# A change to a kernel

A Trainium2 kernel in Tile. Each change is traced through the code before it is run; then its result is given, and at the end why.

## The inputs

From the reference program:

~~~python
D_MODEL = 1024
BATCH = 1
SEQ = 512
DEPTH = 2
GRID_W = 64
Q_BLOCK = 128
ROPE_THETA = 10000.0
EPS = 1e-6
GQA_HEADS = 8
GQA_KV_HEADS = 2
GQA_GROUP = GQA_HEADS // GQA_KV_HEADS
GQA_HEAD_DIM = 64
GQA_WIDTH = GQA_HEADS * GQA_HEAD_DIM
GQA_KV_WIDTH = GQA_KV_HEADS * GQA_HEAD_DIM
MLA_HEADS = 8
MLA_Q_RANK = 256
MLA_KV_RANK = 128
MLA_NOPE_DIM = 64
MLA_ROPE_DIM = 32
MLA_V_DIM = 64
MLA_QK_DIM = MLA_NOPE_DIM + MLA_ROPE_DIM
MLA_WIDTH = MLA_HEADS * MLA_V_DIM
MIX_WIDTH = GQA_WIDTH + MLA_WIDTH
IN_SIZES = (GQA_WIDTH, GQA_KV_WIDTH, GQA_KV_WIDTH, MLA_Q_RANK, MLA_KV_RANK + MLA_ROPE_DIM)
IN_WIDTH = sum(IN_SIZES)
IN_OFFSETS = tuple(int(v) for v in np.cumsum(IN_SIZES)[:-1])
MEM_TOKENS = 256
MEM_HEADS = 4
MEM_HEAD_DIM = 128
MEM_WIDTH = MEM_HEADS * MEM_HEAD_DIM
N_EXPERTS = 16
EXPERT_FF = 512
EC_CAPACITY_FACTOR = 2
kernel_name = "hybrid_gqa_mla_memxattn_ecmoe_encoder"
_drawn_inputs = setup_inputs
def setup_inputs(seed: int = 0) -> dict:
    key = jax.random.key(seed)
    ks = iter(jax.random.split(key, 32))
    L = DEPTH
    def w(shape, fan_in):
        return jax.random.normal(next(ks), shape, jnp.float32) * fan_in ** -0.5
    def gain(shape):
        return 1.0 + 0.02 * jax.random.normal(next(ks), shape, jnp.float32)
    return {
        "x": jax.random.normal(next(ks), (BATCH, SEQ, D_MODEL), jnp.float32),
        "mem": jax.random.normal(next(ks), (BATCH, MEM_TOKENS, D_MODEL), jnp.float32),
        "ln_mix": gain((L, D_MODEL)),
        "w_in": w((L, D_MODEL, IN_WIDTH), D_MODEL),
        "gqa_q_norm": gain((L, GQA_HEAD_DIM)),
        "gqa_k_norm": gain((L, GQA_HEAD_DIM)),
        "mla_q_norm": gain((L, MLA_Q_RANK)),
        "mla_kv_norm": gain((L, MLA_KV_RANK)),
        "w_q_b": w((L, MLA_Q_RANK, MLA_HEADS * MLA_QK_DIM), MLA_Q_RANK),
        "w_kv_b": w((L, MLA_KV_RANK, MLA_HEADS * (MLA_NOPE_DIM + MLA_V_DIM)), MLA_KV_RANK),
        "out_norm_gqa": gain((L, GQA_WIDTH)),
        "out_norm_mla": gain((L, MLA_WIDTH)),
        "w_o": w((L, MIX_WIDTH, D_MODEL), MIX_WIDTH),
        "ln_mem": gain((L, D_MODEL)),
        "ln_mem_kv": gain((L, D_MODEL)),
        "w_mem_q": w((L, D_MODEL, MEM_WIDTH), D_MODEL),
        "w_mem_kv": w((L, D_MODEL, 2 * MEM_WIDTH), D_MODEL),
        "w_mem_o": w((L, MEM_WIDTH, D_MODEL), MEM_WIDTH),
        "ln_ffn": gain((L, D_MODEL)),
        "w_router": w((L, D_MODEL, N_EXPERTS), D_MODEL),
        "w_gate": w((L, N_EXPERTS, D_MODEL, EXPERT_FF), D_MODEL),
        "w_up": w((L, N_EXPERTS, D_MODEL, EXPERT_FF), D_MODEL),
        "w_down": w((L, N_EXPERTS, EXPERT_FF, D_MODEL), EXPERT_FF),
        "ln_final": gain((D_MODEL,)),
    }
def setup_inputs(seed=0):
    import zlib
    import numpy as np
    out = dict(_drawn_inputs(seed))
    spreads = {}
    factors = {'gqa_q_norm': 4.102,
     'gqa_k_norm': 3.811,
     'mla_q_norm': 3.646,
     'out_norm_gqa': 3.047,
     'out_norm_mla': 3.247,
     'ln_mem': 8.0,
     'ln_mem_kv': 8.0,
     'ln_ffn': 3.802,
     'ln_final': 2.922}
    for name, (base, spread) in spreads.items():
        noise = np.random.default_rng([zlib.crc32(name.encode()), seed]).standard_normal(out[name].shape)
        drawn = base * np.exp(spread * noise) if base else spread * noise
        out[name] = __import__('jax').numpy.asarray(drawn.astype(out[name].dtype))
    for name, factor in factors.items():
        out[name] = (out[name] * factor).astype(out[name].dtype)
    return out
~~~

## The kernel

This version passes the check below. Parts that the changes do not touch are left out, as marked.

~~~python
from contextlib import ExitStack
import numpy as np
import concourse.bass as bass
import concourse.tile as tile
from concourse import mybir
from concourse._compat import with_exitstack
F32 = mybir.dt.float32
F32R = mybir.dt.float32r
AF = mybir.ActivationFunctionType
ALU = mybir.AluOpType
AX = mybir.AxisListType
PSUM = bass.MemoryType.PSUM
P = 128
D = 1024
S = 512
L = 2
NB = S // P
ND = D // P
EPS = 1e-6
NE = 16
CAP = 64
FF = 512
EW_KEEP = 2
EW_A = 21
EW_B = 8
NK0 = 1
AFTER = 11
WARM_FROM = (8, 4)
WARM = 3
WARM_T = (1, 3)
XA = (2, 4)
MT = 6
MEM_EARLY = [0, 0, 2, 2]
OUT_EARLY = 3
KEEP_A = 2
KEEP_B = 1
RT = 3
MN = 7
MS = 10
FL_A = 1
P_BUFS = 5
B4 = 11
LA = 4
FO_SPLIT = 4
W_PRIO = 20
PT_M, PT_U, PT_N = 4, (1,3), 64
POOL_M, POOL_U, POOL_N = 2, (1,), 64
EVAC_A = [(0, 1), (0, 3), (1, 1), (1, 3)]
EVAC = [(0, 1), (0, 3), (1, 1), (1, 3)]
EARLY = [(2, 2), (3, 0), (3, 2)]
@with_exitstack
def kernel_body(ctx: ExitStack, tc: tile.TileContext, a: dict, out: bass.AP):
    nc = tc.nc
    const = ctx.enter_context(tc.tile_pool(name="const", bufs=1))
    ew = ctx.enter_context(tc.tile_pool(name="ew", bufs=EW_KEEP))
    kt = ctx.enter_context(tc.tile_pool(name="kt", bufs=1))
    ps = ctx.enter_context(tc.tile_pool(name="ps", bufs=8, space=PSUM))
    uid = [0]
    def nm(s):
        uid[0] += 1
        return f"{s}_{uid[0]}"
    def bank():
        return ps.tile([P, 512], F32, tag="ps", name=nm("ps"))
    x = const.tile([P, NB, D], F32, name="x")
    ident = const.tile([P, P], F32, name="ident")
    nc.scalar.dma_start(ident, a["ident"])
    gains = const.tile([P, L, 43], F32, name="gains")
    nc.scalar.dma_start(gains, a["gains"])
    xd = a["x"].rearrange("(b p) d -> p b d", p=P)
    def load_x(i):
        nc.sync.dma_start(x[:, :, i * 256:i * 256 + 256], xd[:, :, i * 256:i * 256 + 256])
    mhalf = const.tile([P, 16], F32, name="mhalf")
    nc.gpsimd.memset(mhalf, -0.5)
    ones = const.tile([P, 1], F32, name="ones")
    nc.gpsimd.memset(ones, 1.0)
    iota = const.tile([P, CAP], F32, name="iota")
    fold = const.tile([P, NE], F32, name="fold")
    ident_r = const.tile([P, P], F32R, name="ident_r")
    def late_constants():
        nc.sync.dma_start(iota, a["iota"])
        nc.sync.dma_start(fold, a["fold"])
        nc.vector.tensor_copy(ident_r, ident)
    G_MIX, G_MEM, G_MKV, G_FFN, G_CQ, G_CKV, G_OG, G_OM = 0, 8, 16, 24, 32, 34, 35, 39
    def gain(l, base, i):
        return gains[:, l, base + i:base + i + 1]
    def rstd(pool, ss, n, width, tag="rs", eps=EPS):
        v = pool.tile([P, n], F32, tag=tag + "v", name=nm("var"), bufs=2)
        nc.vector.tensor_scalar(v, ss, 1.0 / width, eps, op0=ALU.mult, op1=ALU.add)
        r = pool.tile([P, n], F32, tag=tag, name=nm("rstd"), bufs=2)
        nc.gpsimd.tensor_tensor(out=r, in0=v, in1=mhalf[:, :n], op=ALU.pow)
        return r
    def split(dst_hi, dst_lo, src, scale=1.0):
        if isinstance(scale, float) and scale == 1.0:
            i = nc.scalar.copy(dst_hi, src)
            nc.vector.tensor_tensor(out=dst_lo, in0=src, in1=dst_hi.bitcast(F32), op=ALU.subtract)
        else:
            i = nc.scalar.activation(dst_hi, src, AF.Copy, scale=scale)
            nc.vector.scalar_tensor_tensor(out=dst_lo, in0=src, scalar=scale, in1=dst_hi.bitcast(F32),
                                           op0=ALU.mult, op1=ALU.subtract)
        return i
    class Weights:
        def __init__(self, pool, chunks):
            self.pool, self.chunks, self.made, self.dma, self.i = pool, chunks, [], [], 0
        def make(self, ahead):
            while len(self.made) < min(self.i + ahead, len(self.chunks)):
                src, nk, n = self.chunks[len(self.made)]
                raw = self.pool.tile([P, 2, 512], F32, tag="raw", name=nm("raw"), bufs=3)
                hi = self.pool.tile([P, 2, 512], F32R, tag="whi", name=nm("whi"), bufs=2)
                lo = self.pool.tile([P, 2, 512], F32R, tag="wlo", name=nm("wlo"), bufs=2)
                self.dma.append(nc.sync.dma_start(raw[:, :nk, :n], src))
                with tc.high_priority(offset=W_PRIO):
                    split(hi[:, :nk, :n], lo[:, :nk, :n], raw[:, :nk, :n])
                self.made.append((hi, lo))
        def get(self):
            self.make(2)
            self.i += 1
            return self.made[self.i - 1]
    def mm3(o, lh, ll, rh, rl, start, stop):
        nc.tensor.matmul(o, lh, rh, start=start, stop=False)
        nc.tensor.matmul(o, ll, rh, start=False, stop=False)
        nc.tensor.matmul(o, lh, rl, start=False, stop=stop)
    def square_sum(pool, junk, ss, src, n, scale=1.0):
        j = pool.tile([P, 512], mybir.dt.bfloat16, tag="junk", name=nm("junk"), bufs=1) if junk is None else junk
        nc.scalar.activation(j[:, :n], src, AF.Square, scale=scale, accum_out=ss)
    class Norm:
        def __init__(self, src):
            self.src = src
            self.ss = const.tile([P, NB, 2], F32, tag="nss", name=nm("nss"), bufs=3)
            self.v = const.tile([P, NB], F32, tag="nv", name=nm("nv"), bufs=3)
            self.r = const.tile([P, NB], F32, tag="nr", name=nm("nr"), bufs=3)
        def half(self, b, n, pool, junk=None):
            square_sum(pool, junk, self.ss[:, b, n:n + 1], self.src(b)[:, n * 512:(n + 1) * 512], 512)
        def rstd(self, b):
            ss, v = self.ss[:, b, :], self.v[:, b:b + 1]
            nc.vector.tensor_scalar(v, ss[:, 0:1], 1.0 / D, EPS, op0=ALU.mult, op1=ALU.add)
            nc.vector.scalar_tensor_tensor(out=v, in0=ss[:, 1:2], scalar=1.0 / D, in1=v, op0=ALU.mult, op1=ALU.add)
            nc.gpsimd.tensor_tensor(out=self.r[:, b:b + 1], in0=v, in1=mhalf[:, :1], op=ALU.pow)
            return self.r[:, b:b + 1]
        def apply(self, b, dst):
            nc.vector.tensor_scalar(dst, self.src(b), self.rstd(b), None, op0=ALU.mult)
    def x_norm():
        return Norm(lambda b: x[:, b, :])
    def softmax_exp(pool, s, n, groups=1, scale=None):
        m = pool.tile([P, groups], F32, tag="smm", name=nm("smm"), bufs=6)
        nc.vector.tensor_reduce(out=m, in_=s.rearrange("p (g n) -> p g n", g=groups), axis=AX.X, op=ALU.max, negate=True)
        if scale is not None:
            nc.vector.tensor_scalar(m, m, scale, None, op0=ALU.mult)
        p = pool.tile([P, 512], F32, tag="P", name=nm("P"), bufs=P_BUFS)
        z = pool.tile([P, groups], F32, tag="smz", name=nm("smz"), bufs=6)
        for g in range(groups):
            nc.scalar.activation(p[:, g * n:(g + 1) * n], s[:, g * n:(g + 1) * n], AF.Exp,
                                 bias=m[:, g:g + 1], scale=1.0 if scale is None else scale,
                                 accum_out=z[:, g:g + 1])
        return p, z
    def softmax_div(pool, p, z, n, groups=1, pool_engine=False):
        rz = pool.tile([P, groups], F32, tag="smr", name=nm("smr"), bufs=6)
        nc.vector.reciprocal(out=rz, in_=z)
        if pool_engine:
            nc.gpsimd.tensor_tensor(out=p, in0=p, in1=rz.broadcast_to([P, n]), op=ALU.mult)
            return
        for g in range(groups):
            pg = p[:, g * n:(g + 1) * n]
            nc.vector.tensor_scalar(pg, pg, rz[:, g:g + 1], None, op0=ALU.mult)
    ahead = {}
    ks2 = [[2 * i, 2 * i + 1] for i in range(4)]
    for l in range(L):
        core_s, mix_s = ExitStack(), ExitStack()
        cp = core_s.enter_context(tc.tile_pool(name=f"core{l}", bufs=1, reuse_waits="tile"))
        ap = mix_s.enter_context(tc.tile_pool(name=f"mix{l}", bufs=1, reuse_waits="tile"))
        def b4(shape, dt, n):
            return cp.tile(shape, dt, tag="b4", name=nm(n), bufs=B4)
        chunks = []
        for w, n in (("w_in_a", 384), ("w_in_b", 384), ("w_in_c", 416)):
            chunks += [(a[w][l, i], 2, n) for i in range(4)]
        chunks += [(a["w_q_b"][l, g], 2, 384) for g in range(2)]
        for g in range(2):
            chunks += [(a["w_o"][l, g, n, i], 2, 512) for n in range(2) for i in range(2)]
        for w in ("w_mem_k", "w_mem_v", "w_mem_q")[l:]:
            chunks += [(a[w][l, i], 2, 512) for i in range(4)]
        chunks += [(a["w_mem_o"][l, n, i], 2, 512) for n in range(2) for i in range(2)]
        W = Weights(cp, chunks)
        def gemm_tok(his, los, ks, n, post=()):
            acc = [bank() for _ in range(NB)]
            nk = sum(len(k) for k in ks)
            for ci, kk in enumerate(ks):
                wh, wl = W.get()
                for b in range(NB):
                    bs = slice(b * P, (b + 1) * P)
                    for j, k in enumerate(kk):
                        mm3(acc[b][:, :n], his[k][:, bs], los[k][:, bs], wh[:, j, :n], wl[:, j, :n], k == 0, k == nk - 1)
                    if (ci, b) in post:
                        post[ci, b]()
            return acc
        def transposed(xn, nblk, base, kper, also=None, lazy=False):
            his, los = [], []
            def more():
                th = b4([P, kper, nblk * P], F32R, "hTh")
                tl = b4([P, kper, nblk * P], F32R, "hTl")
                for i in range(kper):
                    d = len(his)
                    pt = bank()
                    for b in range(nblk):
                        nc.tensor.transpose(pt[:, b * P:(b + 1) * P], xn(b)[:, d * P:(d + 1) * P], ident)
                    split(th[:, i, :], tl[:, i, :], pt[:, :nblk * P], gain(l, base, d))
                    if also is not None:
                        also(d, pt[:, :nblk * P])
                    his.append(th[:, i, :])
                    los.append(tl[:, i, :])
            if lazy:
                return his, los, more
            while len(his) < ND:
                more()
            return his, los
        def x_transposed(base, lazy=False):
            return transposed(lambda b: x[:, b, :], NB, base, 2, lazy=lazy)
        his, los, more = x_transposed(G_MIX, lazy=True)
        for i in range(2):
            if l == 0:
                load_x(i)
            W.make(i + 1)
        if l == 0:
            load_x(2)
            load_x(3)
        for i in range(XA[l]):
            more()
        mix_norm, ev = x_norm(), ap.tile([P, NB], F32, tag="ev", name=nm("ev"))
        def mix_rstd():
            for b in range(NB):
                for n in range(2):
                    mix_norm.half(b, n, cp)
                mix_norm.rstd(b)
            nc.vector.tensor_scalar(ev, mix_norm.v, EPS, None, op0=ALU.mult)
        tabs = {}
        qkg = ap.tile([P, 128], F32, tag="qkg", name=nm("qkg"))
        rope_m = ap.tile([P, 2, NB, 32], F32, tag="rope_m", name=nm("rope_m"))
        def rope_tables():
            if l == 0:
                late_constants()
            nc.sync.dma_start(qkg, a["qkg"][:, l])
            nc.sync.dma_start(rope_m, a["rope_m"])
            rope_g = ap.tile([P, 2, NB, 64], F32, tag="rope", name=nm("rope_g"))
            nc.sync.dma_start(rope_g, a["rope_g"])
            for nme, goff, sc in (("q", 0, 0.125), ("k", 64, 1.0)):
                g1 = ap.tile([P, 64], F32, tag="g1" + nme, name=nm("g1"))
                nc.gpsimd.tensor_scalar(g1, qkg[:, goff:goff + 64], sc, None, op0=ALU.mult)
                tcos = ap.tile([P, NB, 64], F32, tag="tc" + nme, name=nm("tc"))
                tsin = ap.tile([P, NB, 64], F32, tag="ts" + nme, name=nm("ts"))
                nc.gpsimd.tensor_tensor(out=tcos, in0=rope_g[:, 0], in1=g1.unsqueeze(1).broadcast_to([P, NB, 64]),
                                        op=ALU.mult)
                for hf in range(2):
# ... lines 251 to 255 left out
        qk = ap.tile([P, NB, 768], F32, tag="u12", name=nm("qk"))
        vg = ap.tile([P, NB, 128], F32, tag="vg", name=nm("vg"))
        cq = ap.tile([P, NB, 416], F32, tag="cq", name=nm("cq"))
        def rope_heads(pt, b, dst, nh, tab):
            w = nh * 64
            pt = pt[:, :w]
            j = ap.tile([P, 384], F32, tag="rsq", name=nm("rsq"))
            nc.scalar.square(j[:, :w], pt)
            ss = ap.tile([P, 8], F32, tag="rss", name=nm("rss"), bufs=2)
# ... lines 265 to 269 left out
            t1 = ap.tile([P, 384], F32, tag="rt1", name=nm("rt1"), bufs=RT)
            t1v = t1[:, :w].rearrange("p (h d) -> p h d", d=64)
            nc.vector.tensor_tensor(out=t1v, in0=pv, in1=tcos[:, b:b + 1, :].broadcast_to([P, nh, 64]), op=ALU.mult)
            t2 = ap.tile([P, 384], F32, tag="rt2", name=nm("rt2"), bufs=2)
# ... lines 274 to 280 left out
            def scale():
                for d in dst:
                    nc.vector.tensor_tensor(out=d, in0=t1v, in1=r.unsqueeze(2).broadcast_to([P, nh, 64]), op=ALU.mult)
            late.append(scale)
        late = []
        def flush(keep):
            while len(late) > keep:
                late.pop(0)()
        def q_cols(b, h0, nh):
            return [qk[:, b, h0 * 64:(h0 + nh) * 64].rearrange("p (h d) -> p h d", d=64)]
# ... lines 291 to 293 left out
        def evac_a(b):
            kc = qk[:, b, 512:768].rearrange("p (h r d) -> p h r d", h=2, r=2)
            rope_heads(acc_a[b][:, 0:128], b, [kc[:, :, r, :] for r in range(2)], 2, tabs["k"])
            rope_heads(acc_a[b][:, 256:384], b, q_cols(b, 0, 2), 2, tabs["q"])
            flush(KEEP_A)
            nc.scalar.activation(vg[:, b, :], acc_a[b][:, 128:256], AF.Copy, scale=mix_norm.r[:, b:b + 1])
# ... lines 300 to 304 left out
        def evac_b(b):
            rope_heads(acc_b[b], b, q_cols(b, 2, 6), 6, tabs["q"])
            flush(KEEP_B if b < NB - 1 else 0)
        class Unit:
            pass
        def stage_a(u):
            u.p, u.z = softmax_exp(cp, u.pair.score(u.r, u.qb), S)
        def stage_a2(u):
            softmax_div(cp, u.p, u.z, S, pool_engine=u.i % POOL_M in POOL_U and u.i < POOL_N)
        def stage_b(u):
            if u.w % 4 == 0:
                u.pair.pt = [b4([P, NB, 256], F32, "PT") for _ in range(2)]
            u.pt = u.pair.pt
            pt = bank()
            for tb in range(NB):
                nc.tensor.transpose(pt[:, tb * P:(tb + 1) * P], u.p[:, tb * P:(tb + 1) * P], ident)
            qs = slice(u.qb % 2 * P, u.qb % 2 * P + P)
            copy = nc.vector.tensor_copy if u.i % PT_M in PT_U and u.i < PT_N else nc.scalar.copy
            copy(u.pt[u.r][:, :, qs], pt.rearrange("p (t q) -> p t q", t=NB))
        def stage_c(u):
# ... lines 325 to 336 left out
        class Group:
            def __init__(self, gbase, norm=None):
                self.gbase, self.norm, self.h, self.l, self.sq = gbase, norm, [], [], None
            def add(self, o):
                t = b4([P, 2, S], F32R, "oT")
                split(t[:, 0, :], t[:, 1, :], o, gain(l, self.gbase, len(self.h)))
                self.h.append(t[:, 0, :])
                self.l.append(t[:, 1, :])
                s2 = ap.tile([P, S], F32, tag="osq", name=nm("osq"), bufs=2)
                nc.scalar.square(s2, o)
                if self.sq is None:
                    self.sq = s2
                else:
                    nc.gpsimd.tensor_tensor(out=self.sq, in0=self.sq, in1=s2, op=ALU.add)
# ... lines 351 to 369 left out
            def pieces(self):
                return [lambda n=n, b=b: self.block(n, b) for n in range(2) for b in range(NB)]
# ... lines 372 to 378 left out
        def prep_kk():
            kk = ap.tile([P, 2, 2, S], F32R, tag="k8", name=nm("kk"), bufs=2)
            st["kk"] = kk
            for h in range(2):
                pk = bank()
                for b in range(NB):
                    nc.tensor.transpose(pk[:, b * P:(b + 1) * P], qk[:, b, 512 + h * P:512 + h * P + P], ident)
                split(kk[:, h, 0, :], kk[:, h, 1, :], pk)
        def prep_q(hp):
            pq = bank()
            for b in range(NB):
                nc.tensor.transpose(pq[:, b * P:(b + 1) * P], qk[:, b, hp * P:(hp + 1) * P], ident)
            t = ap.tile([P, 2, S], F32R, tag="qm4", name=nm("qs"), bufs=4)
            for r in range(2):
                split(t[r * 64:r * 64 + 64, r, :], t[64 - r * 64:128 - r * 64, r, :], pq[r * 64:r * 64 + 64, :])
            st["q", hp] = t
        def pair_g(hp):
            pr = Pair()
            t, kk, kvh = st["q", hp], st["kk"], hp // 2
            def score(r, qb):
                s = bank()
                for i in range(2):
                    nc.tensor.matmul(s, t[:, r, qb * P:(qb + 1) * P], kk[:, kvh, i, :], start=i == 0, stop=i == 1)
                return s
            pr.score, pr.v, pr.grp = score, (lambda r, tb: vg[:, tb, kvh * 64:kvh * 64 + 64]), grp_g
            return pr
        def kr_rows():
            km = ap.tile([P, 2, 2, S], F32R, tag="k8", name=nm("km"), bufs=2)
            pt = bank()
            for b in range(NB):
                nc.tensor.transpose(pt[:96, b * P:(b + 1) * P], cq[:, b, 320:416], ident)
            for i in range(2):
                split(km[64:96, i, 0, :], km[64:96, i, 1, :], pt[64:96, :])
            st.setdefault("km", []).append(km)
# ... lines 413 to 428 left out
        def mla_q(g, b):
            if g == 0 and b == 0:
                st["qm"] = ap.tile([P, NB, 8, 96], F32, tag="u12", name=nm("qm"))
# ... lines 432 to 443 left out
            t1 = ap.tile([P, 4, 32], F32, tag="mt1", name=nm("mt1"), bufs=2)
            t2 = ap.tile([P, 4, 32], F32, tag="mt2", name=nm("mt2"), bufs=2)
# ... lines 446 to 451 left out
        def mla_kv_load():
            st["kvraw"] = b4([P, 2, 512], F32, "kvraw")
            nc.sync.dma_start(st["kvraw"], a["w_kv_b"][l])
        def mla_kv():
            wkh = b4([P, 2, 512], F32R, "wk")
            wvh = b4([P, 2, 512], F32R, "wv")
            raw = st["kvraw"]
            split(wkh[:, 0, :], wkh[:, 1, :], raw[:, 0, :])
            split(wvh[:, 0, :], wvh[:, 1, :], raw[:, 1, :])
            st["wkh"], st["wvh"] = wkh, wvh
            st["vm"] = ap.tile([P, NB, 512], F32, tag="vm", name=nm("vm"))
        def mla_v(b):
            acc = bank()
            bs = slice(b * P, (b + 1) * P)
            ckvT, wvh, vm = st["ckvT"], st["wvh"], st["vm"]
            mm3(acc, ckvT[:, 0, bs], ckvT[:, 1, bs], wvh[:, 0, :], wvh[:, 1, :], True, True)
            nc.scalar.copy(vm[:, b, :], acc)
        def prep_mk(hp):
            km, wkh, ckvT = st["km"][hp % 2], st["wkh"], st["ckvT"]
            pk = bank()
            hs = slice(hp * P, hp * P + P)
            mm3(pk, wkh[:, 0, hs], wkh[:, 1, hs], ckvT[:, 0, :], ckvT[:, 1, :], True, True)
            for i in range(2):
                split(km[0:64, i, 0, :], km[0:64, i, 1, :], pk[i * 64:i * 64 + 64, :])
        def prep_mq(h):
            qm = st["qm"]
            pq = bank()
            for b in range(NB):
                nc.tensor.transpose(pq[:96, b * P:(b + 1) * P], qm[:, b, h, :], ident)
            t = ap.tile([P, 2, S], F32R, tag="qm4", name=nm("qmT"), bufs=4)
            split(t[:96, 0, :], t[:96, 1, :], pq[:96, :], msc)
            st["qm", h] = t
        def pair_m(hp):
            pr = Pair()
            ts = [st["qm", 2 * hp + r] for r in range(2)]
            km, vm = st["km"][hp % 2], st["vm"]
            def score(r, qb):
                s = bank()
                bs = slice(qb * P, (qb + 1) * P)
                mm3(s, ts[r][:96, 0, bs], ts[r][:96, 1, bs], km[:96, r, 0, :], km[:96, r, 1, :], True, True)
                return s
            pr.score, pr.grp = score, grp_m
            pr.v = lambda r, tb: vm[:, tb, (2 * hp + r) * 64:(2 * hp + r) * 64 + 64]
            return pr
        hooks = {}
        def at(i, f):
            hooks.setdefault(i, []).append(f)
# ... lines 499 to 517 left out
        def mem_prelude():
            mn = [b4([P, D], F32, "mn") for _ in range(2)]
            norm = Norm(lambda b: mn[b])
            for b in range(2):
                nc.sync.dma_start(mn[b], a["mem"][:, b, :])
            for b in range(2):
                for n in range(2):
                    norm.half(b, n, cp)
                norm.apply(b, mn[b])
            mem_in["n"] = mn
        class Stream:
            def __init__(self, makers, hooks):
                self.makers, self.hooks, self.units, self.t = makers, hooks, [], 0
                self.n = 8 * len(makers)
# ... lines 532 to 550 left out
            def finish(self):
                last = max(self.n + LA, max(self.hooks))
                while self.t <= last:
                    self.step()
        stream = Stream([lambda hp=hp: pair_g(hp) for hp in range(4)] + [lambda hp=hp: pair_m(hp) for hp in range(4)],
                        hooks)
        post = {cb: lambda b=b: evac_b(b) for b, cb in enumerate(EVAC)}
        for cb in EARLY:
            post[cb] = stream.step
        acc = gemm_tok(his, los, ks2, 416, post=post)
        css = ap.tile([P, 2, NB], F32, tag="css", name=nm("css"))
# ... lines 562 to 564 left out
        def mla_sums(b):
            for i, sl in enumerate((slice(0, 256), slice(256, 384))):
                j = ap.tile([P, 256], F32, tag="cjunk", name=nm("cjunk"))
                c = cq[:, b, sl]
                nc.vector.scalar_tensor_tensor(out=j[:, :c.shape[-1]], in0=c, scalar=1.0, in1=c, op0=ALU.mult,
                                               op1=ALU.mult, accum_out=css[:, i, b:b + 1])
        def mla_norm():
            st["rq"] = rstd(ap, css[:, 0, :], NB, 256, tag="rcq")
            st["rkv"] = rstd(ap, css[:, 1, :], NB, 128, tag="rckv")
            kt1 = ap.tile([P, NB, 32], F32, tag="kt1", name=nm("kt1"))
            kt2 = ap.tile([P, NB, 32], F32, tag="kt2", name=nm("kt2"))
            kr = cq[:, :, 384:416]
            nc.gpsimd.tensor_tensor(out=kt1, in0=kr, in1=rope_m[:, 0], op=ALU.mult)
            nc.gpsimd.tensor_tensor(out=kt2[:, :, 0:16], in0=kr[:, :, 16:32], in1=rope_m[:, 1, :, 0:16], op=ALU.mult)
            nc.gpsimd.tensor_tensor(out=kt2[:, :, 16:32], in0=kr[:, :, 0:16], in1=rope_m[:, 1, :, 16:32], op=ALU.mult)
            nc.gpsimd.tensor_tensor(out=kr, in0=kt1, in1=kt2, op=ALU.add)
        def mla_scale(b):
            nc.vector.tensor_scalar(cq[:, b, 256:384], cq[:, b, 256:384], st["rkv"][:, b:b + 1], None, op0=ALU.mult)
        for b in range(NB):
            hooks.setdefault(len(EARLY) + 1 + b, []).append(lambda b=b: mla_sums(b))
            at(MS + b, lambda b=b: mla_scale(b))
        hooks[MN].append(mla_norm)
        at(62, mem_prelude)
# ... lines 588 to 593 left out
        ewa = moe.enter_context(tc.tile_pool(name=f"ewa{l}", bufs=EW_A, side="right", reuse_waits="tile"))
        def ring_tile():
            return ewa.tile([P, 1024], F32, tag="ew", name=nm("ew"), bufs=EW_A)
# ... lines 597 to 600 left out
            def next_gain(d, pt):
                nc.scalar.activation(mt[d // 4][:, d % 4, :], pt, AF.Copy, scale=gain(l + 1, G_MKV, d))
# ... lines 603 to 637 left out
        def out_part(n, b, ks):
            if n not in wo:
                wo[n] = [W.get() for _ in range(2)]
            if (n, b) not in early:
                early[n, b] = bank()
            acc = early[n, b]
            bs = slice(b * P, (b + 1) * P)
            for k in ks:
                wh, wl = wo[n][k // 2]
                mm3(acc, oh[k][:, bs], ol[k][:, bs], wh[:, k % 2, :], wl[:, k % 2, :], k == 0, k == 3)
            return acc
# ... lines 649 to 711 left out
        def next_keys(ks):
            if ks[0] == 0:
                t = kt.tile([P, 1024], F32, tag="kt", name=nm("kT"))
# ... lines 715 to 725 left out
        wr = cp.tile([P, ND, NE], F32, tag="wr", name=nm("wr"))
        nc.sync.dma_start(wr, a["wr"][:, l])
        wrg = cp.tile([P, ND, 32], F32, tag="wrg", name=nm("wrg"))
# ... lines 729 to 732 left out
        lgt = cp.tile([P, NB, P], F32, tag="P", name=nm("lgt"), bufs=P_BUFS)
        aff = const.tile([P, NB, NE], F32, tag="aff", name=nm("aff"))
        def out_block(n, b):
            acc = out_part(n, b, (2, 3) if (n, b) in early else range(4))
            xs = x[:, b, n * 512:(n + 1) * 512]
            nc.vector.tensor_tensor(out=xs, in0=acc, in1=xs, op=ALU.add)
            ffn_norm.half(b, n, cp)
            if n == 1:
                ffn_norm.rstd(b)
        ht = {}
        def features(n, b):
            if n == 0:
                ht[b] = b4([P, ND, P], F32, "rht")
            pt = bank()
            for i in range(4):
                d = n * 4 + i
                nc.tensor.transpose(pt[:, i * P:(i + 1) * P], x[:, b, d * P:(d + 1) * P], ident)
            src = pt.rearrange("p (d t) -> p d t", d=4)
            nc.scalar.copy(ht[b][:, n * 4:n * 4 + 2, :], src[:, 0:2])
            nc.vector.tensor_copy(ht[b][:, n * 4 + 2:n * 4 + 4, :], src[:, 2:4])
        def logits(n, b):
            if n == 0:
                plg[b] = bank()
            for j in range(4):
                d = n * 4 + j
                nc.tensor.matmul(plg[b][32 * j:32 * j + 32, 0:P], wrg[:, d, :], ht[b][:, d, :], start=n == 0, stop=n == 1)
            if n == 1:
                nc.scalar.copy(lgt[:, b, :], plg[b][:, 0:P])
        def scaled(b):
            nc.tensor.matmul(plg[b][:, P:P + NE], lgt[:, b, :], fold, start=True, stop=True)
        def affinity(b):
            lg, r = plg[b][:, P:P + NE], ffn_norm.r[:, b:b + 1]
            m = cp.tile([P, 1], F32, tag="am", name=nm("am"), bufs=2)
            nc.vector.tensor_reduce(out=m, in_=lg, axis=AX.X, op=ALU.max, negate=True)
            nc.vector.tensor_scalar(m, m, r, None, op0=ALU.mult)
            z = cp.tile([P, 1], F32, tag="az", name=nm("az"), bufs=2)
            nc.scalar.activation(aff[:, b, :], lg, AF.Exp, bias=m, scale=r, accum_out=z)
            rz = cp.tile([P, 1], F32, tag="ar", name=nm("ar"), bufs=2)
            nc.vector.reciprocal(out=rz, in_=z)
            nc.vector.tensor_scalar(aff[:, b, :], aff[:, b, :], rz, None, op0=ALU.mult)
        def turned(b):
            if b == 0:
                plg["T"] = bank()
            nc.tensor.transpose(plg["T"][:NE, b * P:(b + 1) * P], aff[:, b, :], ident)
# ... lines 777 to 794 left out
        mp = moe.enter_context(tc.tile_pool(name=f"moe{l}", bufs=1, reuse_waits="tile"))
        xh = mp.tile([P, NB, D], F32R, tag="xh", name=nm("xh"))
        xl = mp.tile([P, NB, D], F32R, name=nm("xl"))
        small = mp.tile([P, 1024], F32, tag="xg", name=nm("small"), bufs=3)
# ... lines 799 to 801 left out
        affs = mp.tile([P, NB, NE, 2, 2], F32R, name=nm("affs"))
        pos = mp.tile([P, 4, NB, 4], F32, name=nm("pos"))
        ewb = moe.enter_context(tc.tile_pool(name=f"ewb{l}", bufs=EW_B, reuse_waits="tile"))
# ... lines 805 to 814 left out
        work = mp.tile([P, 2, S], F32, tag="oh", name=nm("work"), bufs=1)
        wk, cs = work[:NE, 0, :], work[:NE, 1, :]
        idle = bank()
        def warm(behind, n):
            nc.tensor.matmul(idle[:8, 0:P], behind, ident[:NE, :], start=True, stop=True)
            for _ in range(n):
                nc.tensor.matmul(idle, xh[:, 0, 0:P], xh[:, 0, 0:512], start=True, stop=True)
# ... lines 822 to 841 left out
            def pair(q, cs):
                use.extend((2 * q + i, c) for c in cs for i in range(2))
# ... lines 844 to 861 left out
        def load(u, slot):
            src = a["moe"][l, use[u][0], use[u][1]]
            if len(slot) == 2:
                parts = [pool.tile([P, 512], F32, tag=tag, name=nm("ew"), bufs=bufs) for pool, tag, bufs in slot]
                for i in range(2):
                    nc.sync.dma_start(parts[i], src[:, i * 512:i * 512 + 512])
            else:
                pool, tag, bufs = slot
                t = pool.tile([P, 1024], F32, tag=tag, name=nm("ew"), bufs=bufs)
                nc.sync.dma_start(t, src)
                parts = [t[:, i * 512:i * 512 + 512] for i in range(2)]
            loaded[u] = parts
# ... lines 874 to 878 left out
        def chunk(e, c):
            u = used[0]
            used[0] += 1
            assert use[u] == (e, c)
            if u not in loaded:
                load(u, ring[(u - len(ring) - len(once)) % len(ring)])
            return loaded.pop(u)
        class Experts:
            pass
        def gather(g):
            oh = mp.tile([P, NB, 256], F32R, tag="oh", name=nm("oh"), bufs=1)
# ... lines 890 to 895 left out
            for i, e in enumerate(prs):
                e.p = 2 * g + i
                e.xg = mp.tile([P, ND, P], F32, tag="xg", name=nm("xg"), bufs=3)
            def fill(d):
                pg = bank()
                for b in range(NB):
                    nc.tensor.matmul(pg[:, :256], xh[:, b, d * P:(d + 1) * P], oh[:, b, :], start=b == 0, stop=False)
                    nc.tensor.matmul(pg[:, :256], xl[:, b, d * P:(d + 1) * P], oh[:, b, :], start=False,
                                     stop=b == NB - 1)
                for i, e in enumerate(prs):
                    nc.scalar.activation(e.xg[:, d, :], pg[:, i * P:i * P + P], AF.Copy, scale=gain(l, G_FFN, d))
# ... lines 907 to 910 left out
        def selection(e):
            pS = bank()
            pSr = pS.bitcast(F32R)
            for b in range(NB):
                nc.tensor.transpose(pSr[:, b * P:(b + 1) * P], e.oh[:, b, :], ident_r)
            e.sel = mp.tile([P, S], F32R, tag="sel", name=nm("sel"), bufs=1)
            nc.scalar.copy(e.sel, pS)
        def gates(e):
            pgt = bank()
            for b in range(NB):
                nc.tensor.matmul(pgt[:, 0:8], e.oh[:, b, :],
                                 affs[:, b, 2 * e.p:2 * e.p + 2].rearrange("p e h c -> p (e h c)"),
                                 start=b == 0, stop=b == NB - 1)
            e.gt = mp.tile([P, 2], F32, tag="gt", name=nm("gt"), bufs=2)
            g2 = mp.tile([P, 2], F32, tag="g2", name=nm("g2"), bufs=2)
            for i in range(2):
                sl = slice(i * 64, i * 64 + 64)
                nc.vector.tensor_copy(g2[sl, :], pgt[sl, 4 * i:4 * i + 2])
                nc.vector.tensor_tensor(out=e.gt[sl, :], in0=pgt[sl, 4 * i + 2:4 * i + 4], in1=g2[sl, :], op=ALU.add)
        def up_half(e, acc, w, kc):
            for j in range(4):
                k = kc * 4 + j
                if j % 2 == 0:
                    ch = [chunk(2 * e.p + i, w * 4 + k // 2) for i in range(2)]
                while e.fill and len(e.fill) > ND - 3 - k:
                    e.fill.pop(0)()
                for i in range(2):
                    nc.tensor.matmul(acc[i * 64:i * 64 + 64, :], e.xg[:, k, i * 64:i * 64 + 64],
                                     ch[i][j % 2], start=k == 0, stop=k == 7)
        def hid_t(e):
            pH = bank()
            for f in range(4):
                nc.tensor.transpose(pH[:, f * P:(f + 1) * P], e.hid[:, f * P:(f + 1) * P], ident)
            e.y = []
            e.hT = mp.tile([P, 4, P], F32, tag="sg", name=nm("hT"), bufs=1)
            nc.scalar.copy(e.hT, pH.rearrange("p (f s) -> p f s", f=4))
        def down(e, n, parts=(0, 1)):
# ... lines 948 to 956 left out
            if parts[-1] == 1:
                t = mp.tile([P, 2, 512], F32R, tag="y", name=nm("y"), bufs=2)
                e.last = split(t[:, 0, :], t[:, 1, :], e.py)
                e.y.append((t[:, 0, :], t[:, 1, :]))
        def scatter(e, n):
            last = l == L - 1 and e.p == NE // 2 - 1
            for b in range(NB):
# ... lines 964 to 969 left out
                if last and n == 0:
                    if b == 0:
                        e.out = mp.tile([P, NB, D], F32, tag="xh", name=nm("fo"))
# ... lines 973 to 977 left out
        def half(b, n):
            last_norm.half(b, n, mp, mp.tile([P, 1024], F32, tag="xg", name=nm("junk"), bufs=3))
        def final(b, o):
            r = last_norm.r[:, b:b + 1]
            nc.scalar.activation(o[:, 0:512], o[:, 0:512], AF.Copy, scale=r)
            nc.vector.scalar_tensor_tensor(out=o[:, 512:1024], in0=x[:, b, 512:1024], scalar=r, in1=lnf[:, 512:1024],
                                           op0=ALU.mult, op1=ALU.mult)
            if FO_SPLIT > b:
                nc.sync.dma_start(out[b * P:(b + 1) * P, :], o)
            else:
                for n in range(2):
                    nc.sync.dma_start(out[b * P:(b + 1) * P, n * 512:n * 512 + 512], o[:, n * 512:n * 512 + 512])
        last_norm = x_norm()
        prev = None
        for g in range(4):
            for e in gather(g):
# ... lines 994 to 1013 left out
                sg = mp.tile([P, FF], F32, tag="sg", name=nm("sg"), bufs=1)
# ... lines 1015 to 1021 left out
        if l == L - 1:
            lnf = mp.tile([P, D], F32, tag="oh", name=nm("lnf"), bufs=1)
# ... lines 1024 to 1034 left out
def _rope_tables(rot):
    axis = rot // 2
    row = np.repeat(np.arange(S // 64, dtype=np.float32), 64)
    col = np.tile(np.arange(64, dtype=np.float32), S // 64)
    inv = np.float32(10000.0) ** (-np.arange(0, axis, 2, dtype=np.float32) / np.float32(axis))
    ang = np.concatenate([row[:, None] * inv[None, :], col[:, None] * inv[None, :]], axis=-1).astype(np.float32)
    c, s = np.cos(ang), np.sin(ang)
    t = np.stack([np.concatenate([c, c], -1), np.concatenate([-s, s], -1)])
    return np.ascontiguousarray(t.reshape(2, NB, P, rot).transpose(2, 0, 1, 3)).astype(np.float32)
def _layout(i):
    def kchunk(w, nk):
        l, k, n = w.shape
        return np.ascontiguousarray(w.reshape(l, k // (P * nk), nk, P, n).transpose(0, 1, 3, 2, 4))
    def cols(g):
        return g.reshape(L, -1, P)
# ... lines 1050 to 1063 left out
    a["fold"] = np.tile(np.eye(32, NE, dtype=np.float32), (4, 1))
# ... lines 1065 to 1086 left out
def kernel(**inputs):
    import concourse.bacc as bacc
    from concourse.bass_utils import run_bass_kernel_spmd
    arrays = _layout({k: np.asarray(v) for k, v in inputs.items()})
    nc = bacc.Bacc("TRN2", target_bir_lowering=False, num_devices=1)
    aps = {k: nc.dram_tensor(k, v.shape, mybir.dt.from_np(v.dtype), kind="ExternalInput").ap()
           for k, v in arrays.items()}
    out = nc.dram_tensor("out", (S, D), F32, kind="ExternalOutput").ap()
    with tile.TileContext(nc) as tc:
        kernel_body(tc, aps, out)
    r = run_bass_kernel_spmd(nc, [arrays], core_ids=[0])
    return r.results[0]["out"].reshape(1, S, D)
~~~

## The check

Each version is built for the chip and then run in the instruction-level simulator with its race detector on. The run must end, and the outputs must be finite and agree with the reference within bounds. A version can fail by a data race, a semaphore race, a deadlock, NaN or inf, wrong values, a read of memory that it has not written, or a refusal by the build. The simulator fills memory that was never written with NaN and refuses most reads of bytes that still belong to an earlier tile. Tile gives a tile its slot at its first write; tiles of one tag take their slots in the order in which the code first writes them, while other ready work may be reordered; a deadlock over slots is found when the kernel is built.

## Change 1, to the kernel above

~~~diff
--- before.py
+++ after.py
@@ -43,11 +43,11 @@
 LA = 4
 FO_SPLIT = 4
 W_PRIO = 20
-PT_M, PT_U, PT_N = 4, (1,3), 64
+PT_M, PT_U, PT_N = 4, (1,), 64
 POOL_M, POOL_U, POOL_N = 2, (1,), 64
 EVAC_A = [(0, 1), (0, 3), (1, 1), (1, 3)]
 EVAC = [(0, 1), (0, 3), (1, 1), (1, 3)]
-EARLY = [(2, 2), (3, 0), (3, 2)]
+EARLY = [(2, 0), (2, 2), (3, 0), (3, 2)]
 @with_exitstack
 def kernel_body(ctx: ExitStack, tc: tile.TileContext, a: dict, out: bass.AP):
     nc = tc.nc
~~~

### Trace

1. The diff has two hunks of constants.
   - `PT_U` goes from `(1,3)` to `(1,)`. In `stage_b` this picks the engine that copies PSUM bank `pt` into the "PT" tiles. Shapes and tags are unchanged.
   - `EARLY` gains `(2, 0)` and has length 4. It feeds `post[cb] = stream.step` and the key `len(EARLY) + 1 + b` of the `mla_sums` hooks, which touch tile `css`, `cq` and the `cjunk` tile.

2. PT copy engine. `copy = nc.vector.tensor_copy if u.i % PT_M in PT_U and u.i < PT_N else nc.scalar.copy`.
   - Unit 0: 0%4=0, ScalarE before and after.
   - Unit 1: VectorE, unchanged.
   - Unit 3: 3 is no longer in the tuple, so ScalarE.
   - Unit 63: 63%4=3, ScalarE.

   Is the operand legal? The source is F32 PSUM and the destination an F32 SBUF tile. The Trainium skill's PSUM page lets ScalarE read PSUM, and unit 0 takes that form already. Each copy writes its own `qs` columns of `u.pt[u.r]`, and the waits come from dependency tracking on the same tiles. This hunk closes.

3. Key collision in `post`. `post` holds EVAC keys (0,1), (0,3), (1,1), (1,3), then EARLY keys (2,0), (2,2), (3,0), (3,2). None coincide. `if (ci, b) in post` is tested for ci 0..3 and b 0..3, so four steps run inside the third GEMM: t=0 at (2,0), t=1 at (2,2), t=2 at (3,0), t=3 at (3,2).

4. Are the GQA columns ready at (2,0)? `evac_b(3)` runs at (1,3), and its `flush(KEEP_B if b < NB - 1 else 0)` empties `late`. The last `qk` scale is therefore issued before (2,0). Any score made there reads a completely issued `qk`.

5. Banks at (2,0). The pool has 8. The current `acc` takes 4, and the four `acc_b` banks have had their last printed use by (1,3). That leaves 4 for the transposes and scores of a step. The body of `step` is left out, so exact demand is not formed; the printed lines show no bank held across it beyond `acc`.

6. Hooks at small indices. One more step now runs before `gemm_tok` returns, and so before the `cq` evacuation in left-out lines 562 to 564. A hook at index 3 that reads `cq` would be early, but lines 499 to 517 are left out and decide that.

7. `mla_sums` keys. `hooks.setdefault(len(EARLY) + 1 + b, []).append(lambda b=b: mla_sums(b))`.
   - Before: b=0,1,2,3 go to 4,5,6,7.
   - After: they go to 5,6,7,8.

   `hooks[MN].append(mla_norm)` has MN=7. The key exists, since b=2 creates 7, so no KeyError arises. But where does b=3 stand relative to `mla_norm`?

8. Tracing the list by step:
   - Before, step 7 held `mla_sums(3)` and then `mla_norm`, because the append follows the loop. All four columns were summed.
   - After, step 5 writes `css[:, :, 0]`, step 6 writes column 1, step 7 writes column 2 and then runs `mla_norm`, and step 8 writes column 3.

   `finish` walks `self.t` upward with `self.step()`, so key 8 comes after key 7.

9. What does `mla_norm` read? `st["rq"] = rstd(ap, css[:, 0, :], NB, 256, tag="rcq")`, where `rstd` issues `nc.vector.tensor_scalar(v, ss, 1.0 / width, eps, ...)` over all 4 columns. Column 3 belongs to `css = ap.tile([P, 2, NB], F32, tag="css", ...)`, a fresh tile of this layer. Its printed writer is `accum_out=css[:, i, b:b + 1]`, with b=3 traced only at step 8. Lines 562 to 564 are left out; nothing printed suggests a fill of `css`, and the passing code needs none.

10. Could scheduling rescue it? Dependencies are recorded in trace order. The read at step 7 precedes the write at step 8, so the relation is write-after-read, and the write is held behind the read. No schedule supplies the sum first. The second call, on `css[:, 1, :]`, has the same hole.

11. Where it travels. `v` column 3 goes through `ALU.pow` into `rq` and `rkv`. `mla_scale(3)` at MS+3=13 multiplies `cq[:, 3, 256:384]` by `rkv` column 3. With the NaN fill, NaN would follow downstream, but the unwritten read is its origin and is met first. In layer 1 the same columns would be stale or unwritten again.

12. `mla_scale` order against `mla_sums`. Scales are at 10..13 and sums at 5..8, so the sums still see unscaled `cq`. This closes.

13. Weighing. The PT hunk, bank use and `qk` readiness show no fault. The possible index-3 hook rests on left-out lines. The certain fault is the fixed `MN = 7` against the key shifted by `len(EARLY)`: `mla_norm` reads column 3 of `css` before any write, on every schedule, in layer 0. The forecast is a read of never-written memory, with NaN as its consequence.

Verdict before the run: it reads memory that it has not written, or goes out of bounds (chance of passing: 3 in 100).

### Result

The version read memory that it had not written, or went out of bounds.

~~~text
RuntimeError: Attempt to read data for sbuf tensor css_191_847 (id: 177) accessed memory that's partially uninitialized
~~~

## Trying a fix

Step 9 of the trace found it: `css` is the message's tensor css_191_847 (id 177), and column 3 is its uninitialized part. Keys 4 to 7 for `mla_sums` put all four sums before `mla_norm`; moving `MN` could pass left-out readers of `rq`.

~~~diff
--- before.py
+++ after.py
@@ -582,5 +582,5 @@
             nc.vector.tensor_scalar(cq[:, b, 256:384], cq[:, b, 256:384], st["rkv"][:, b:b + 1], None, op0=ALU.mult)
         for b in range(NB):
-            hooks.setdefault(len(EARLY) + 1 + b, []).append(lambda b=b: mla_sums(b))
+            hooks.setdefault(len(EARLY) + b, []).append(lambda b=b: mla_sums(b))
             at(MS + b, lambda b=b: mla_scale(b))
         hooks[MN].append(mla_norm)
~~~

With four entries in `EARLY` the sums return to keys 4 to 7, and `mla_norm` is appended after `mla_sums(3)` at key 7. Steps 0 to 3 run inside the GEMM, so key 4 is still ahead when the hooks are registered, likely with `cq` already evacuated. The remaining risk is a left-out hook at key 3 that reads `cq`; it looks small. Chance of passing: 86 in 100.

The patched version passed the check.

The run confirms that the order is mended; the patched version was not run on a chip. The patch cures the fault and keeps both hunks, including the step at (2, 0). It gives up one step of distance between the last step inside the GEMM and the first sum. That left-out lines read `rq`, fill `cq` early enough and hook nothing harmful at key 3 was guessed; the pass bears out only the last two. Neither hunk was run alone.

## Why change 1 failed

The rule is that Tile orders accesses as they are traced: a read traced before the write of its bytes makes the write wait, and no schedule supplies the value. It comes from the code and Tile's dependency tracking. Before the change, `mla_sums(3)` and `mla_norm` shared key 7, and the append order protected the read.

A chip would be harmed too (not run): `rq` and `rkv` for block 3 would come from leftover SBUF bytes, and the code uses `rkv` to scale `cq`.

The trace in hindsight. The forecast was right, by the true cause. Steps 7 and 8 decided it, and both hold.

Step 8 assumed that hook keys follow the step count, though the body of `step` is left out. Step 9 leaned on left-out lines holding no fill of `css`. The message settles that no complete fill existed. Step 5 on bank demand and step 6 on a hook at index 3 rested on left-out lines. The failing run left the hook open, but it had been built, and a deadlock over slots is found when the kernel is built, so bank demand was settled; the patched version keeps four entries in `EARLY` and passed, so neither is a fault there. It also keeps `PT_U` at `(1,)`, which bears out step 2. No second fault was claimed, and none showed.

To carry over. When a change alters the length of a list and that length offsets some scheduled hooks, recompute every key and compare it with consumers pinned at fixed indices, including the append order where both share a key.
